# Final-norm tail on the scalar engine: target column of the early Sqrt activation that precedes the row squaring

A Trainium2 kernel in raw Bass, reviewed for correctness before it was run.

## The reference

~~~python
import jax, jax.numpy as jnp
from jax import lax
import numpy as np
D_MODEL = 1024
BATCH = 1
SEQ = 256
DEPTH = 1
DEC_BATCH = 8
DEC_SEQ = 1
PAST_LEN = 2048
PAGE_SIZE = 128
D_RNN = D_MODEL
RNN_HEADS = 16
RNN_BLOCK = D_RNN // RNN_HEADS
CONV_W = 4
RG_C = 8.0
SSD_EXPAND = 2
D_INNER = SSD_EXPAND * D_MODEL
SSD_HEAD_DIM = 64
SSD_HEADS = D_INNER // SSD_HEAD_DIM
SSD_GROUPS = 4
HEADS_PER_GROUP = SSD_HEADS // SSD_GROUPS
D_STATE = 128
SSD_CONV_DIM = D_INNER + 2 * SSD_GROUPS * D_STATE
CHUNK = 128
N_EXPERTS = 32
TOP_K = 4
D_EXPERT = D_MODEL
SWIGLU_LIMIT = 7.0
SWIGLU_ALPHA = 1.702
EXPERT_BLOCK = 128
EPS = 1e-6
IN_SPLITS = (D_RNN,
             2 * D_RNN,
             2 * D_RNN + D_INNER,
             2 * D_RNN + D_INNER + SSD_CONV_DIM,
             2 * D_RNN + D_INNER + SSD_CONV_DIM + SSD_HEADS,
             2 * D_RNN + D_INNER + SSD_CONV_DIM + SSD_HEADS + D_MODEL)
N_IN = IN_SPLITS[-1] + D_MODEL
kernel_name = 'hybrid_rglru_ssd_moe_step'
def rmsnorm(x, g):
    xf = x.astype(jnp.float32)
    y = xf * lax.rsqrt(jnp.mean(xf * xf, axis=-1, keepdims=True) + EPS)
    return (y * g.astype(jnp.float32)).astype(x.dtype)
def causal_conv(x, buf, w, b):
    xx = jnp.concatenate([buf.astype(x.dtype), x], axis=1)
    c = x.shape[-1]
    y = lax.conv_general_dilated(xx, w[:, None, :].astype(x.dtype), window_strides=(1,), padding='VALID',
                                 dimension_numbers=('NWC', 'WIO', 'NWC'), feature_group_count=c)
    return y + b.astype(x.dtype), xx[:, -(CONV_W - 1):].astype(buf.dtype)
def rg_lru(x, h0, w_rg, b_rg, w_ig, b_ig, lam):
    bsz, L, _ = x.shape
    xb = x.reshape(bsz, L, RNN_HEADS, RNN_BLOCK)
    r = jax.nn.sigmoid(jnp.einsum('blhi,hij->blhj', xb, w_rg) + b_rg).reshape(bsz, L, D_RNN)
    i = jax.nn.sigmoid(jnp.einsum('blhi,hij->blhj', xb, w_ig) + b_ig).reshape(bsz, L, D_RNN)
    log_a = (-RG_C * r.astype(jnp.float32)) * jax.nn.softplus(-lam.astype(jnp.float32))
    a = jnp.exp(log_a)
    mult = jnp.sqrt(-jnp.expm1(2.0 * log_a))
    bt = mult * (i * x).astype(jnp.float32)
    def combine(lhs, rhs):
        a1, b1 = lhs
        a2, b2 = rhs
        return a1 * a2, a2 * b1 + b2
    a_cum, b_cum = lax.associative_scan(combine, (a, bt), axis=1)
    h = a_cum * h0.astype(jnp.float32)[:, None] + b_cum
    return h.astype(x.dtype), h[:, -1].astype(h0.dtype)
def ssd_chunked(x, dt, A, Bm, Cm, s0):
    b, L = x.shape[:2]
    q = min(CHUNK, L)
    nc = -(-L // q)
    pad = nc * q - L
    padf = lambda t: jnp.pad(t, [(0, 0), (0, pad)] + [(0, 0)] * (t.ndim - 2))
    x, dt, Bm, Cm = padf(x), padf(dt), padf(Bm), padf(Cm)
    x = x.reshape(b, nc, q, SSD_GROUPS, HEADS_PER_GROUP, SSD_HEAD_DIM)
    dt = dt.reshape(b, nc, q, SSD_GROUPS, HEADS_PER_GROUP)
    Bm = Bm.reshape(b, nc, q, SSD_GROUPS, D_STATE)
    Cm = Cm.reshape(b, nc, q, SSD_GROUPS, D_STATE)
    a_cum = jnp.cumsum(dt * A.reshape(SSD_GROUPS, HEADS_PER_GROUP), axis=2)
    xdt = x * dt[..., None]
    ac = jnp.moveaxis(a_cum, 2, -1)
    diff = ac[..., :, None] - ac[..., None, :]
    causal = jnp.tril(jnp.ones((q, q), dtype=bool))
    decay = jnp.exp(jnp.where(causal, diff, -jnp.inf))
    cb = jnp.einsum('bcqgn,bckgn->bcgqk', Cm, Bm)
    y_diag = jnp.einsum('bcgqk,bcghqk,bckghp->bcqghp', cb, decay, xdt)
    a_last = a_cum[:, :, -1]
    decay_st = jnp.exp(a_last[:, :, None] - a_cum)
    states = jnp.einsum('bcqgn,bcqgh,bcqghp->bcghpn', Bm, decay_st, xdt)
    def step(carry, inp):
        st, dec = inp
        return carry * dec[..., None, None] + st, carry
    s_init = s0.reshape(b, SSD_GROUPS, HEADS_PER_GROUP, SSD_HEAD_DIM, D_STATE)
    s_fin, prev = lax.scan(step, s_init, (jnp.moveaxis(states, 1, 0), jnp.moveaxis(jnp.exp(a_last), 1, 0)))
    prev = jnp.moveaxis(prev, 0, 1)
    y_off = jnp.einsum('bcqgn,bcghpn,bcqgh->bcqghp', Cm, prev, jnp.exp(a_cum))
    y = (y_diag + y_off).reshape(b, nc * q, SSD_HEADS, SSD_HEAD_DIM)[:, :L]
    return y, s_fin.reshape(b, SSD_HEADS, SSD_HEAD_DIM, D_STATE)
def mixer(u, lru_conv0, lru_h0, ssd_conv0, ssd_s0, w_in, conv_lru_w, conv_lru_b, w_rg, b_rg, w_ig, b_ig,
          lam, w_proj_a, conv_ssd_w, conv_ssd_b, dt_bias, a_log, d_skip, ssd_norm, w_proj_b, w_out):
    b, L, _ = u.shape
    proj = u @ w_in
    lru_x, lru_gate, z, xbc, dt_raw, g_a, g_b = jnp.split(proj, IN_SPLITS, axis=-1)
    xc, lru_conv1 = causal_conv(lru_x, lru_conv0, conv_lru_w, conv_lru_b)
    h, lru_h1 = rg_lru(xc, lru_h0, w_rg, b_rg, w_ig, b_ig, lam)
    branch_a = (jax.nn.gelu(lru_gate) * h) @ w_proj_a
    xbc_c, ssd_conv1 = causal_conv(xbc, ssd_conv0, conv_ssd_w, conv_ssd_b)
    xbc_c = jax.nn.silu(xbc_c).astype(jnp.float32)
    xs, Bm, Cm = jnp.split(xbc_c, [D_INNER, D_INNER + SSD_GROUPS * D_STATE], axis=-1)
    dt = jax.nn.softplus(dt_raw.astype(jnp.float32) + dt_bias.astype(jnp.float32))
    A = -jnp.exp(a_log.astype(jnp.float32))
    xh = xs.reshape(b, L, SSD_HEADS, SSD_HEAD_DIM)
    y, ssd_s1 = ssd_chunked(xh, dt, A, Bm.reshape(b, L, SSD_GROUPS, D_STATE),
                            Cm.reshape(b, L, SSD_GROUPS, D_STATE), ssd_s0.astype(jnp.float32))
    y = y + d_skip.astype(jnp.float32)[:, None] * xh
    y = y.reshape(b, L, D_INNER) * jax.nn.silu(z.astype(jnp.float32))
    yg = y.reshape(b, L, SSD_GROUPS, D_INNER // SSD_GROUPS)
    yg = yg * lax.rsqrt(jnp.mean(yg * yg, axis=-1, keepdims=True) + EPS)
    y = (yg.reshape(b, L, D_INNER) * ssd_norm.astype(jnp.float32)).astype(u.dtype)
    branch_b = y @ w_proj_b
    merged = jax.nn.sigmoid(g_a) * branch_a + jax.nn.sigmoid(g_b) * branch_b
    return merged @ w_out, (lru_conv1, lru_h1, ssd_conv1, ssd_s1.astype(ssd_s0.dtype))
def moe(u, w_router, b_router, w_gate_up, b_gate_up, w_down, b_down):
    b, L, D = u.shape
    xt = u.reshape(-1, D)
    T = xt.shape[0]
    logits = (xt @ w_router + b_router).astype(jnp.float32)
    top_v, top_i = lax.top_k(logits, TOP_K)
    gates = jax.nn.softmax(top_v, axis=-1)
    n_assign = T * TOP_K
    flat_e = top_i.reshape(-1)
    flat_g = gates.reshape(-1)
    flat_tok = jnp.arange(n_assign, dtype=jnp.int32) // TOP_K
    order = jnp.argsort(flat_e)
    sorted_e = flat_e[order]
    counts = jnp.bincount(flat_e, length=N_EXPERTS)
    padded = (counts + EXPERT_BLOCK - 1) // EXPERT_BLOCK * EXPERT_BLOCK
    pend = jnp.cumsum(padded)
    pstart = pend - padded
    ustart = jnp.cumsum(counts) - counts
    dest = pstart[sorted_e] + jnp.arange(n_assign) - ustart[sorted_e]
    n_blocks = -(-n_assign // EXPERT_BLOCK) + N_EXPERTS
    n_rows = n_blocks * EXPERT_BLOCK
    row_tok = jnp.zeros((n_rows,), jnp.int32).at[dest].set(flat_tok[order])
    row_g = jnp.zeros((n_rows,), jnp.float32).at[dest].set(flat_g[order])
    block_e = jnp.minimum(jnp.searchsorted(pend, jnp.arange(n_blocks) * EXPERT_BLOCK, side='right'),
                          N_EXPERTS - 1)
    xr = xt[row_tok].reshape(n_blocks, EXPERT_BLOCK, D)
    def expert_block(args):
        xb, e = args
        gu = xb @ w_gate_up[e] + b_gate_up[e]
        gate, up = gu[:, :D_EXPERT], gu[:, D_EXPERT:]
        gate = jnp.minimum(gate, SWIGLU_LIMIT)
        up = jnp.clip(up, -SWIGLU_LIMIT, SWIGLU_LIMIT)
        act = (up + 1.0) * (gate * jax.nn.sigmoid(SWIGLU_ALPHA * gate))
        return act @ w_down[e] + b_down[e]
    yr = lax.map(expert_block, (xr, block_e)).reshape(n_rows, D)
    y = jnp.zeros((T, D), jnp.float32).at[row_tok].add(yr.astype(jnp.float32) * row_g[:, None])
    return y.astype(u.dtype).reshape(b, L, D)
def setup_inputs(seed: int = 0) -> dict:
    key = jax.random.key(seed)
    ks = iter(jax.random.split(key, 40))
    f32 = jnp.float32
    nrm = lambda shape, scale: jax.random.normal(next(ks), shape, f32) * scale
    s = jax.random.uniform(next(ks), (DEPTH, D_RNN), f32, 0.9, 0.999) ** (1.0 / RG_C)
    lam = jnp.log(s) - jnp.log1p(-s)
    dt0 = jnp.exp(jax.random.uniform(next(ks), (DEPTH, SSD_HEADS), f32, float(np.log(1e-3)), float(np.log(1e-1))))
    dt_bias = dt0 + jnp.log(-jnp.expm1(-dt0))
    a_log = jnp.log(jax.random.uniform(next(ks), (DEPTH, SSD_HEADS), f32, 1.0, 16.0))
    return {
        'x_prompt': nrm((BATCH, SEQ, D_MODEL), 1.0),
        'x_sample': nrm((DEC_BATCH, DEC_SEQ, D_MODEL), 1.0),
        'state_lru_conv': nrm((DEPTH, DEC_BATCH, CONV_W - 1, D_RNN), 1.0),
        'state_lru_h': nrm((DEPTH, DEC_BATCH, D_RNN), 0.5),
        'state_ssd_conv': nrm((DEPTH, DEC_BATCH, CONV_W - 1, SSD_CONV_DIM), 1.0),
        'state_ssd': nrm((DEPTH, DEC_BATCH, SSD_HEADS, SSD_HEAD_DIM, D_STATE), 0.1),
        'norm_mix': 1.0 + nrm((DEPTH, D_MODEL), 0.02),
        'w_in': nrm((DEPTH, D_MODEL, N_IN), D_MODEL ** -0.5),
        'conv_lru_w': nrm((DEPTH, CONV_W, D_RNN), CONV_W ** -0.5),
        'conv_lru_b': nrm((DEPTH, D_RNN), 0.01),
        'w_rg': nrm((DEPTH, RNN_HEADS, RNN_BLOCK, RNN_BLOCK), RNN_BLOCK ** -0.5),
        'b_rg': nrm((DEPTH, RNN_HEADS, RNN_BLOCK), 0.01),
        'w_ig': nrm((DEPTH, RNN_HEADS, RNN_BLOCK, RNN_BLOCK), RNN_BLOCK ** -0.5),
        'b_ig': nrm((DEPTH, RNN_HEADS, RNN_BLOCK), 0.01),
        'lam': lam,
        'w_proj_a': nrm((DEPTH, D_RNN, D_MODEL), D_RNN ** -0.5),
        'conv_ssd_w': nrm((DEPTH, CONV_W, SSD_CONV_DIM), CONV_W ** -0.5),
        'conv_ssd_b': nrm((DEPTH, SSD_CONV_DIM), 0.01),
        'dt_bias': dt_bias,
        'a_log': a_log,
        'd_skip': 1.0 + nrm((DEPTH, SSD_HEADS), 0.02),
        'ssd_norm': 1.0 + nrm((DEPTH, D_INNER), 0.02),
        'w_proj_b': nrm((DEPTH, D_INNER, D_MODEL), D_INNER ** -0.5),
        'w_out': nrm((DEPTH, D_MODEL, D_MODEL), D_MODEL ** -0.5),
        'norm_ffn': 1.0 + nrm((DEPTH, D_MODEL), 0.02),
        'w_router': nrm((DEPTH, D_MODEL, N_EXPERTS), D_MODEL ** -0.5),
        'b_router': nrm((DEPTH, N_EXPERTS), 0.01),
        'w_gate_up': nrm((DEPTH, N_EXPERTS, D_MODEL, 2 * D_EXPERT), D_MODEL ** -0.5),
        'b_gate_up': nrm((DEPTH, N_EXPERTS, 2 * D_EXPERT), 0.01),
        'w_down': nrm((DEPTH, N_EXPERTS, D_EXPERT, D_MODEL), D_EXPERT ** -0.5),
        'b_down': nrm((DEPTH, N_EXPERTS, D_MODEL), 0.01),
        'norm_final': 1.0 + nrm((D_MODEL,), 0.02),
    }
def reference(x_prompt, x_sample, state_lru_conv, state_lru_h, state_ssd_conv, state_ssd,
              norm_mix, w_in, conv_lru_w, conv_lru_b, w_rg, b_rg, w_ig, b_ig, lam, w_proj_a,
              conv_ssd_w, conv_ssd_b, dt_bias, a_log, d_skip, ssd_norm, w_proj_b, w_out,
              norm_ffn, w_router, b_router, w_gate_up, b_gate_up, w_down, b_down, norm_final):
    bp = x_prompt.shape[0]
    xp, xs = x_prompt, x_sample
    p_lc, p_lh, p_sc, p_ss = [], [], [], []
    s_lc, s_lh, s_sc, s_ss = [], [], [], []
    for l in range(DEPTH):
        mix_p = (w_in[l], conv_lru_w[l], conv_lru_b[l], w_rg[l], b_rg[l], w_ig[l], b_ig[l], lam[l],
                 w_proj_a[l], conv_ssd_w[l], conv_ssd_b[l], dt_bias[l], a_log[l], d_skip[l], ssd_norm[l],
                 w_proj_b[l], w_out[l])
        ffn_p = (w_router[l], b_router[l], w_gate_up[l], b_gate_up[l], w_down[l], b_down[l])
        zero_st = (jnp.zeros((bp, CONV_W - 1, D_RNN), state_lru_conv.dtype),
                   jnp.zeros((bp, D_RNN), state_lru_h.dtype),
                   jnp.zeros((bp, CONV_W - 1, SSD_CONV_DIM), state_ssd_conv.dtype),
                   jnp.zeros((bp, SSD_HEADS, SSD_HEAD_DIM, D_STATE), state_ssd.dtype))
        m, (lc, lh, sc, ss) = mixer(rmsnorm(xp, norm_mix[l]), *zero_st, *mix_p)
        xp = xp + m
        xp = xp + moe(rmsnorm(xp, norm_ffn[l]), *ffn_p)
        p_lc.append(lc); p_lh.append(lh); p_sc.append(sc); p_ss.append(ss)
        m, (lc, lh, sc, ss) = mixer(rmsnorm(xs, norm_mix[l]), state_lru_conv[l], state_lru_h[l],
                                    state_ssd_conv[l], state_ssd[l], *mix_p)
        xs = xs + m
        xs = xs + moe(rmsnorm(xs, norm_ffn[l]), *ffn_p)
        s_lc.append(lc); s_lh.append(lh); s_sc.append(sc); s_ss.append(ss)
    y_prompt = rmsnorm(xp, norm_final)
    y_sample = rmsnorm(xs, norm_final)
    return (y_prompt, y_sample,
            jnp.stack(p_lc), jnp.stack(p_lh), jnp.stack(p_sc), jnp.stack(p_ss),
            jnp.stack(s_lc), jnp.stack(s_lh), jnp.stack(s_sc), jnp.stack(s_ss))
_drawn_inputs = setup_inputs
def setup_inputs(seed=0):
    import zlib
    import numpy as np
    out = dict(_drawn_inputs(seed))
    spreads = {}
    factors = {'b_rg': 26.762, 'b_ig': 7.519, 'b_gate_up': 8.0, 'b_down': 8.0, 'norm_final': 8.352}
    for name, (base, spread) in spreads.items():
        noise = np.random.default_rng([zlib.crc32(name.encode()), seed]).standard_normal(out[name].shape)
        drawn = base * np.exp(spread * noise) if base else spread * noise
        out[name] = __import__('jax').numpy.asarray(drawn.astype(out[name].dtype))
    for name, factor in factors.items():
        out[name] = (out[name] * factor).astype(out[name].dtype)
    return out
~~~

## The kernel before

This version failed with a data race:

~~~text
RaceCondition: Single-core race (core 0)
WRITE(ring) without proper synchronization with prior op WRITE(ring) which is Activation instruction #442, but this WRITE is only synchronized with Activation instructions through #440.
Prior Instruction I-1808 : ACT Activation out=[dt.float32@ring_set:[[24576, 128], [1, 1]]] in=[dt.float32@ones_set:[[128, 128], [1, 1]], 0, 1, 0] func=ActivationFunctionType.Sqrt 
Current Instruction I-1810 : ACT Activation wait:S[fin_sum]>=1 out=[dt.float32@ring_set:[[24576, 128], [1, 512]], dt.float32@conv_set+7232:[[8448, 128], [1, 1]]] in=[dt.float32@conv_set:[[8448, 128], [1, 512]], 0, 1, 0] func=ActivationFunctionType.Square  update:S[sq_sum]++1
~~~

Parts that the change does not touch are left out, as marked.

~~~python
from contextlib import ExitStack
import concourse.bass as bass
from concourse import mybir
from concourse.alu_op_type import AluOpType as ALU
ACT = mybir.ActivationFunctionType
F32 = mybir.dt.float32
U32 = mybir.dt.uint32
I32 = mybir.dt.int32
AXX = mybir.AxisListType.X
P = 128
D = 1024
KT = D // P
TP = 256
TS = 8
NT = TP + TS
CHUNK = 128
CW = 4
HIST = CW - 1
CIN = HIST + TP + CW * TS
S_IN = HIST + TP
HEADS, HD, GROUPS, NS = 32, 64, 4, 128
HPG = HEADS // GROUPS
E, TOPK, SLOTS = 32, 4, 64
MAXP = -(-NT // SLOTS)
EPS = 1e-6
NEG = -1e30
XS, BT, CT, LX = 0, 16, 20, 24
NCONV = 32
GATE, Z, GA, GB, NPLAIN = 0, 8, 24, 32, 40
W_COL = [4096, 5120, 6144, 0, 1024, 2048, 3072, 7200, 8224]
DT_COL = 7168
FILL = (0,), (1,), (2,), (3,), (4,), (5,), (6,), (7,)
SLOT = 2048
NSLOT = 12
MSLOT = 16
ROUND = 2
PAIR = 2 * SLOTS
PAIRS = E // 2
CHUNKS = 24
def build(nc, a):
    with ExitStack() as ctx:
        def sb(name, shape, dt=F32):
            return ctx.enter_context(nc.sbuf_tensor(name, shape, dt))
        def sem(name):
            return ctx.enter_context(nc.semaphore(name))
        ring = sb("ring", [P, NSLOT * SLOT])
        plain_t = sb("plain", [P, NPLAIN * NT])
        conv_t = sb("conv", [P, NCONV * NT])
        xT_t = sb("xT", [P, KT * NT])
        xnT_t = sb("xnT", [P, KT * NT])
        ident = sb("ident", [P, P])
        ones = sb("ones", [P, P])
        before = sb("before", [P, P])
        cmask = sb("cmask", [P, P])
# ... lines 55 to 64 left out
        ex = ex_t[0:HEADS, 0:P].rearrange("p (h c) -> p h c", c=P // HEADS)
        stream = [ring[:, s * SLOT:(s + 1) * SLOT] for s in range(NSLOT)]
        stream += [ex_t[:, :], plain_t[:, GB * NT:GB * NT + SLOT], conv_t[:, 3 * D:3 * D + SLOT], xnT_t[:, 0:SLOT]]
        A0 = 4 * SLOT
        def arena(start, size):
            return ring[:, A0 + start:A0 + start + size]
        cin = arena(0, NCONV * CIN).rearrange("p (t n) -> p t n", n=CIN)
        T0 = NCONV * CIN
# ... lines 73 to 125 left out
        rows_out = u_tok
        squares = ring[:, 0:3 * D].rearrange("p (t d) -> p t d", t=3)
        at = [6 * D]
        def scratch(*shape):
# ... lines 130 to 153 left out
        ROWS = (P, P, TS)
        ac_dram = nc.dram_tensor("ac_dram", [HEADS, TP], F32, kind="Internal").ap()
        x_dram = nc.dram_tensor("x_dram", [HEADS * HD, TS], F32, kind="Internal").ap()
        y_dram = nc.dram_tensor("y_dram", [HEADS * HD, TS], F32, kind="Internal").ap()
        bc_dram = nc.dram_tensor("bc_dram", [TS, 2 * GROUPS * NS], F32, kind="Internal").ap()
        ps = [ctx.enter_context(nc.psum_tensor(f"bank{i}", [P, 512], F32)) for i in range(8)]
# ... lines 160 to 196 left out
        S = {name: sem(name) for name in names}
# ... lines 198 to 318 left out
        def _(pool):
            link = linker(pool, pool_step)
            nc.gpsimd.memset(ones[:, :], 1.0)
            link(nc.gpsimd.memset(ident[:, :], 0.0))
            nc.gpsimd.affine_select(out=ident[:, :], in_=ident[:, :], compare_op=ALU.not_equal, fill=1.0,
# ... lines 324 to 401 left out
        def _(act):
# ... lines 403 to 414 left out
            act.wait_ge(emptied["s"], nth["ss0"] + 1)
            nc.scalar.activation(rstd[:, 0, :], rstd[:, 0, :], ACT.Sqrt).then_inc(S["rms_ready"], 1)
            act.wait_ge(S["lam_abs"], 1)
            nc.scalar.activation(lt[1], lt[1], ACT.Exp, scale=-1.0).then_inc(S["lam_exp"], 1)
# ... lines 419 to 432 left out
            nc.scalar.activation(dtw[1], dtw[1], ACT.Exp, scale=-1.0).then_inc(S["dt_exp"], 1)
            take_tiles(LX, LX + 4)
            act.wait_ge(S["conv_done"], 1)
            for t in range(0, LX, 8):
                nc.scalar.activation(conv[:, t:t + 8, :], conv[:, t:t + 8, :], ACT.Silu).then_inc(S["silu_done"], 1)
                take_tiles(LX + 4 + t // 4, LX + 6 + t // 4)
            act.wait_ge(S["wdec_in"], 1)
            nc.scalar.activation(wdec, wdec, ACT.Exp).then_inc(S["wdec_exp"], 1)
            take_tiles(34, 40)
            for q in range(8):
                b = take_bank(act, f"ho{q}")
                nc.scalar.copy(hist_out[0:35, 512 * q:512 * q + 512], b[0:35, :]).then_inc(emptied["s"], 1)
            act.wait_ge(emptied["s"], nth["ho7"] + 1)
            act.dma_start(a["out_4"][0, 0], hist_out[0:3, 0:3072]).then_inc(S["hist_stored"], 16)
            act.dma_start(a["out_8"][0, :, 2, :], hist_out[27:35, 0:3072]).then_inc(S["hist_stored"], 16)
            act.dma_start(a["out_2"][0, 0], hist_out[0:3, 3072:4096]).then_inc(S["hist_stored"], 16)
            act.dma_start(a["out_6"][0, :, 2, :], hist_out[27:35, 3072:4096]).then_inc(S["hist_stored"], 16)
            act.dma_start(a["out_8"][0, :, 0:2, :], a["state_ssd_conv"][0, :, 1:3, :]).then_inc(S["hist_stored"], 16)
            act.dma_start(a["out_6"][0, :, 0:2, :], a["state_lru_conv"][0, :, 1:3, :]).then_inc(S["hist_stored"], 16)
            act.wait_ge(S["conv_done"], 2)
            for c in range(2):
                b = take_bank(act, f"bt{c}")
                nc.scalar.copy(b_tok[:, c].rearrange("p g n -> p (g n)"), b[:, :]).then_inc(emptied["s"], 1)
            for c in range(2):
                b = take_bank(act, f"cb{c}")
                nc.scalar.copy(cb[:, c].rearrange("p g n -> p (g n)"), b[:, :]).then_inc(emptied["s"], 1)
            for w in range(2):
                b = take_bank(act, f"bc{w}")
                nc.scalar.copy(bc_rows[0:TS, 512 * w:512 * w + 512], b[0:TS, :]).then_inc(emptied["s"], 1)
            act.wait_ge(emptied["s"], nth["bc1"] + 1)
            act.dma_start(bc_dram[:, :], bc_rows[0:TS, :]).then_inc(S["bc_stored"], 16)
            for t in range(KT):
                b = take_bank(act, f"rg{t}")
                nc.scalar.activation(lru[0][:, t, :], b[:, 0:NT], ACT.Sigmoid, bias=b_rg[:, t:t + 1]).then_inc(emptied["s"], 1)
                b = take_bank(act, f"ig{t}")
                nc.scalar.activation(lru[1][:, t, :], b[:, 0:NT], ACT.Sigmoid, bias=b_ig[:, t:t + 1]).then_inc(emptied["s"], 1)
            act.wait_ge(emptied["s"], nth["ig7"] + 1)
            for t in range(KT):
                ins = nc.scalar.activation(lru[2][:, t, :], lru[0][:, t, :], ACT.Exp, scale=sp8n[:, t:t + 1])
            ins.then_inc(S["a_ready"], 1)
            act.wait_ge(S["a_ready"], 1)
            for t in range(KT):
                ins = nc.scalar.activation(lru[0][:, t, :], lru[0][:, t, :], ACT.Tanh, scale=sp4[:, t:t + 1])
            ins.then_inc(S["u_ready"], 1)
            act.wait_ge(S["hist_stored"], 96)
            take_tiles(40, 41)
            act.wait_ge(S["u_ready"], 1)
            nc.scalar.activation(lru[0], lru[0], ACT.Sqrt).then_inc(S["sqrt_done"], 1)
            take_tiles(41, 42)
            nc.scalar.activation(plain[:, GATE:GATE + 8, :], plain[:, GATE:GATE + 8, :], ACT.Gelu_apprx_tanh).then_inc(S["sqrt_done"], 1)
            act.wait_ge(S["smp_ready"], 1)
            nc.scalar.activation(da_s, da_s, ACT.Exp).then_inc(S["da_exp"], 1)
            take_tiles(42, 48)
            for q in range(2):
                b = take_bank(act, f"hl{q}")
                nc.scalar.copy(h_out_t[0:9, 512 * q:512 * q + 512], b[0:9, :]).then_inc(emptied["s"], 1)
            act.wait_ge(emptied["s"], nth["hl1"] + 1)
            act.dma_start(a["out_3"][0], h_out_t[0:1, :]).then_inc(S["hl_stored"], 16)
            act.dma_start(a["out_7"][0], h_out_t[1:9, :]).then_inc(S["hl_stored"], 16)
            for g in range(GROUPS):
                b = take_bank(act, f"s0{g}")
                nc.scalar.copy(s0T[:, 512 * g:512 * g + 512], b[:, :]).then_inc(emptied["s"], 1)
                b = take_bank(act, f"fs{g}")
                if g >= 2:
                    act.wait_ge(S[f"fs_stored{g % 2}"], 16)
                nc.scalar.copy(fin_st[:, g % 2].rearrange("p t n -> p (t n)"), b[:, :]).then_inc(emptied["s"], 1)
                act.wait_ge(emptied["s"], nth[f"fs{g}"] + 1)
                act.dma_start(a["out_5"][0, 0].rearrange("(g t h) q n -> g (h q) t n", t=4, h=2)[g], fin_st[:, g % 2]).then_inc(S[f"fs_stored{g % 2}"], 16)
            def decay_since_start(g):
                act.wait_ge(c_spread[g % 2], 16 * (g // 2) + 16)
                nc.scalar.activation(c_dec[g % 2], c_dec[g % 2], ACT.Exp).then_inc(S["cdec_exp"], 1)
            def decay_between(i):
                act.wait_ge(S["dec_in"], i + 1)
                nc.scalar.activation(m_dec[i % 2], m_dec[i % 2], ACT.Exp).then_inc(S["dec_exp"], 1)
            def load_bc(half):
                for g in range(GROUPS):
                    src = bc_dram[4 * half:4 * half + 4, :].rearrange("b (w g n) -> g b w n", w=2, g=GROUPS)[g]
                    act.dma_start(bc[half][32 * g:32 * g + 32], src.unsqueeze(0).to_broadcast([32, 4, 2, NS])).then_inc(bc_landed[half], 16)
            act.wait_ge(S["bc_stored"], 16)
            load_bc(0)
            decay_between(0)
            for i in range(2 * GROUPS):
                for t in FILL[i]:
                    take_tiles(48 + t, 49 + t)
                if i + 1 >= GROUPS and i + 1 < 2 * GROUPS:
                    decay_since_start(i + 1 - GROUPS)
                if i + 1 < 2 * GROUPS:
                    decay_between(i + 1)
            act.wait_ge(filled, index["y13"] + 1)
            load_bc(1)
            take_tiles(48 + sum(map(len, FILL)), 56)
            act.wait_ge(S["acc_emptied"], 56)
            nc.scalar.activation(plain[:, Z:Z + 16, :], plain[:, Z:Z + 16, :], ACT.Silu).then_inc(S["z_silu"], 1)
            act.wait_ge(S["hl_stored"], 32)
            take_tiles(56, 72)
            act.wait_ge(S["acc_emptied"], 72)
            nc.scalar.activation(plain[:, GA:GA + 16, :], plain[:, GA:GA + 16, :], ACT.Sigmoid).then_inc(S["ga_ready"], 1)
            take_tiles(72, 76)
            for g in range(GROUPS):
                act.wait_ge(S["yz_ready"], g + 1)
                nc.scalar.activation(plain[:, Z + 4 * g:Z + 4 * g + 4, :], yT[:, 4 * g:4 * g + 4, :], ACT.Square).then_inc(S["ysq_ready"], 1)
            take_tiles(76, 77)
            for g in range(GROUPS):
                b = take_bank(act, f"gn{g}")
                nc.scalar.activation(rstd[:, g, :], b[:, 0:NT], ACT.Copy, bias=EPS, scale=4.0 / 2048).then_inc(emptied["s"], 1)
            act.wait_ge(emptied["s"], nth["gn3"] + 1)
            nc.scalar.activation(rstd[:, :, :], rstd[:, :, :], ACT.Sqrt).then_inc(S["yrms_ready"], 1)
            take_tiles(77, 80)
            act.dma_start(w_router, a["w_router"][0].rearrange("(k p) e -> p k e", p=P)).then_inc(S["router_loaded"], 16)
            act.dma_start(b_router, a["b_router"].to_broadcast([P, E])).then_inc(S["router_loaded"], 16)
            act.wait_ge(S["acc_ready"], 80)
            for n in range(4):
                act.dma_start(e_bias[E * n:E * n + E, :], a["b_gate_up"][0][:, 512 * n:512 * n + 512]).then_inc(S["bias_loaded"], 16)
            act.dma_start(y_out[0:E, :], a["b_down"][0]).then_inc(S["bias_loaded"], 16)
            b = take_bank(act, "ss1")
            nc.scalar.activation(rstd[:, 0, :], b[:, 0:NT], ACT.Copy, bias=EPS, scale=1.0 / D).then_inc(emptied["s"], 1)
            act.wait_ge(emptied["s"], nth["ss1"] + 1)
            nc.scalar.activation(rstd[:, 0, :], rstd[:, 0, :], ACT.Sqrt).then_inc(S["x1rms_ready"], 1)
            act.dma_start(n_final, a["norm_final"].rearrange("(o d) -> o d", o=1).to_broadcast([P, D])).then_inc(S["final_loaded"], 16)
            def take_rows(w, dst):
                for t, n in enumerate(ROWS):
                    for h in range(2):
                        b = take_bank(act, f"{w}{t}{h}")
                        nc.scalar.copy(dst[0:n, t, 512 * h:512 * h + 512], b[0:n, :]).then_inc(emptied["s"], 1)
            take_rows("u", u_tok)
            act.wait_ge(S["gates_in"], 3)
            for t, n in enumerate(ROWS):
                ins = nc.scalar.activation(gates[0:n, t, :], gates[0:n, t, :], ACT.Exp)
            ins.then_inc(S["gates_exp"], 1)
            act.wait_ge(S["passes_ready"], 1)
            n_passes = act.value_load(passes[0:1, 0:1], min_val=1, max_val=MAXP)
            def take_gathered(g, h):
                act.wait_ge(S["xg_filled"], 2 * g + h + 1)
                nc.scalar.copy(xg[:, 512 * h:512 * h + 512], p_xg[h][:, :]).then_inc(S["xg_ready"], 1)
            def take_turned(g, h):
                act.wait_ge(S["xt_filled"], 2 * g + h + 1)
                nc.scalar.copy(xt[:, 4 * h:4 * h + 4, :].rearrange("p c s -> p (c s)"), p_xt[h][:, :]).then_inc(S["xt_ready"], 1)
            def squash(m):
                act.wait_ge(S["g1_ready"], m + 1)
                nc.scalar.activation(sg, g1, ACT.Sigmoid, scale=1.702).then_inc(S["sg_ready"], 1)
            def take_hidden(m, w):
                act.wait_ge(S["ht_filled"], m + 1)
                nc.scalar.copy(ht[:, w].rearrange("p c s -> p (c s)"), p_ht[:, :]).then_inc(S["ht_ready"], 1)
            def first_tokens(g):
                for h in range(2):
                    take_gathered(g, h)
                for h in range(2):
                    take_turned(g, h)
            act.wait_ge(S["comb_emptied"], 2)
            act.wait_ge(S["bias_loaded"], 80)
            nc.scalar.copy(y_out[:, 0:1], y_out[:, 0:1]).then_inc(S["y_copied"], 1)
            def take_pair(p, q, final):
                i = PAIRS * p + q
                squash(2 * i)
                take_hidden(2 * i, 0)
                act.wait_ge(S["pg_filled"], i + 2)
                nc.scalar.copy(pgt, p_pg[:, 0:NT]).then_inc(S["pgt_ready"], 1)
                squash(2 * i + 1)
                if not final:
                    take_gathered(i + 1, 0)
                    take_gathered(i + 1, 1)
                    take_hidden(2 * i + 1, 1)
                    take_turned(i + 1, 0)
                    take_turned(i + 1, 1)
                    act.wait_ge(S["w_used"], CHUNKS * i + CHUNKS)
                    for h in range(2):
                        ins = nc.scalar.copy(y_out[:, 512 * h:512 * h + 512], p_y[h][:, :])
                    ins.then_inc(S["y_copied"], 1)
                    return
                def take_rest(t):
                    n = ROWS[t]
                    for h in range(2):
                        act.wait_ge(S["x_filled"], 6 * p + 2 * t + h + 1)
                        nc.scalar.copy(x_rest[t][0:n, 512 * h:512 * h + 512], p_rest[t][h][0:n, :]).then_inc(S["x_taken"], 1)
                take_rest(0)
                take_hidden(2 * i + 1, 1)
                take_rest(1)
                take_rest(2)
                act.wait_ge(S["y_half"], p + 1)
                nc.scalar.copy(y_out[:, 0:512], p_y[0][:, :]).then_inc(S["y_half_copied"], 1)
                act.wait_ge(S["w_used"], CHUNKS * i + CHUNKS)
                nc.scalar.copy(y_out[:, 512:D], p_y[1][:, :]).then_inc(S["y_copied"], 1)
            with act.Fori(0, n_passes) as p:
                first_tokens(PAIRS * p)
                with act.If(p < 1):
                    act.wait_ge(S["pg_filled"], 1)
                    nc.scalar.copy(pgt[0:E, :], p_pg[0:E, 0:NT]).then_inc(S["pgt_ready"], 1)
                with act.Fori(0, PAIRS - 1) as q:
                    take_pair(p, q, False)
                take_pair(p, PAIRS - 1, True)
            def square_rows(t):
                n = ROWS[t]
                for h in range(2):
                    act.wait_ge(S["fin_sum"], 2 * t + h + 1)
                    nc.scalar.activation(squares[0:n, t, 512 * h:512 * h + 512], rows_out[0:n, t, 512 * h:512 * h + 512],
                                         ACT.Square, accum_out=ssq_h[0:n, t, h:h + 1]).then_inc(S["sq_sum"], 1)
            def root_rows(t):
                n = ROWS[t]
                act.wait_ge(S["rms_in"], t + 1)
                nc.scalar.activation(ssq[0:n, t:t + 1], ssq[0:n, t:t + 1], ACT.Sqrt).then_inc(S["fin_rms"], 1)
            nc.scalar.activation(squares[:, 0, 0:1], ones[:, 0:1], ACT.Sqrt)
            square_rows(0)
            square_rows(1)
            root_rows(0)
            act.wait_ge(S["scale_ready"], 1)
            nc.scalar.activation(rows_out[:, 0, :], rows_out[:, 0, :], ACT.Copy, scale=ssq[:, 0:1]).then_inc(S["fin_scale"], 1)
            square_rows(2)
            root_rows(1)
            root_rows(2)
        @block.tensor
        def _(pe):
            pe.wait_ge(S["ident_set"], 1)
            def turn(out, src, k):
                return nc.tensor.transpose(out, src, ident[0:k, 0:k])
            pe.wait_ge(S["x_loaded"], 32)
            for k in range(KT):
                b = open_bank(f"x{k}")
                for t in range(3):
                    n = P if t < 2 else TS
                    ins = turn(b[:, P * t:P * t + n], x_rows[0:n, t, P * k:P * k + P], n)
                ins.then_inc(filled, 1)
            def sum_squares(name, sq_of, n, ready, per):
                b = open_bank(name)
                for k in range(n):
                    if per:
                        pe.wait_ge(ready, k + 1)
                    ins = mm(b[:, 0:NT], ones[:, :], sq_of(k), k == 0, k == n - 1)
                ins.then_inc(filled, 1)
            sum_squares("ss0", lambda k: sq[:, k, :], KT, S["squares_ready"], True)
            pe.wait_ge(S["vec_loaded"], 160)
            pe.wait_ge(S["dskip_spread"], 1)
            b = open_bank("vec")
            turn(b[:, 0:120], rows_a[0:120, :], 120)
            turn(b[:, 128:240], rows_b[0:112, :], 112).then_inc(filled, 1)
            pe.wait_ge(S["consts_set"], 1)
            def in_tile(g, t):
                slot, m = t // 2, t % 2
                if m == 0:
                    pe.wait_ge(landed[slot], 16 * g + 16)
                first = isinstance(g, int) and g == t == 0
                if not first:
                    pe.wait_ge(S["acc_emptied"], 8 * g + t - 1)
                for k in range(KT):
                    w = stream[slot][:, 256 * k + P * m:256 * k + P * m + P]
                    if first:
                        pe.wait_ge(S["xn_ready"], k + 1)
                    ins = mm(ps[m][:, 0:NT], w, xnT[:, k, :], k == 0, k == KT - 1)
                ins.then_inc(S["acc_ready"], 1)
            def in_groups(g0, n):
                if n == 1:
                    for t in range(8):
                        in_tile(g0, t)
                else:
                    with pe.Fori(g0, g0 + n) as g:
                        for t in range(8):
                            in_tile(g, t)
            in_groups(0, 1)
            pe.wait_ge(S["hist_loaded"], 48)
            for q in range(2):
                b = open_bank(f"hist{q}")
                for j in range(16):
                    t = 16 * q + j
                    ins = turn(b[:, 24 * j:24 * j + 24], hist_rows[0:24, P * t:P * t + P], 24)
                ins.then_inc(filled, 1)
            b = open_bank("h0")
            for t in range(KT):
                ins = turn(b[:, TS * t:TS * t + TS], h0_rows[0:TS, P * t:P * t + P], TS)
            ins.then_inc(filled, 1)
            in_groups(1, 2)
            b = open_bank("dt")
            wdt = arena(T0 + 3 * KT * NT, KT * HEADS).rearrange("p (k c) -> p k c", k=KT)
            pe.wait_ge(S["heads_loaded"], 48)
            for k in range(KT):
                ins = mm(b[0:HEADS, 0:NT], wdt[:, k, :], xnT[:, k, :], k == 0, k == KT - 1)
            ins.then_inc(filled, 1)
            in_groups(3, 1)
            pe.wait_ge(S["diag_ready"], 1)
            b = open_bank("tok")
            for w, src in enumerate((dtT, dtT, acT, acT)):
                turn(b[:, HEADS * w:HEADS * w + HEADS], src[:, CHUNK * (w % 2):CHUNK * (w % 2) + CHUNK], HEADS)
            mm(b[:, 128:192], ones[0:HEADS, :], diag, True, True).then_inc(filled, 1)
            in_groups(4, 1)
            for q in range(8):
                b = open_bank(f"ho{q}")
                for j in range(4):
                    ins = turn(b[0:35, P * j:P * j + P], cin[:, 4 * q + j, TP:CIN], P)
                ins.then_inc(filled, 1)
            pe.wait_ge(S["silu_done"], 3)
            for c in range(2):
                for g in range(GROUPS):
                    b = open_bank(f"xs{c}{g}")
                    for j in range(4):
                        ins = turn(b[:, P * j:P * j + P], conv[:, XS + 4 * g + j, CHUNK * c:CHUNK * c + CHUNK], P)
                    ins.then_inc(filled, 1)
            for c in range(2):
                b = open_bank(f"bt{c}")
                for g in range(GROUPS):
                    ins = turn(b[:, P * g:P * g + P], conv[:, BT + g, CHUNK * c:CHUNK * c + CHUNK], P)
                ins.then_inc(filled, 1)
            for c in range(2):
                b = open_bank(f"cb{c}")
                for g in range(GROUPS):
                    w = slice(CHUNK * c, CHUNK * c + CHUNK)
                    ins = mm(b[:, P * g:P * g + P], conv[:, BT + g, w], conv[:, CT + g, w], True, True)
                ins.then_inc(filled, 1)
            pe.wait_ge(S["ex_set"], 1)
            b = open_bank("smp")
            w = ex.rearrange("p h c -> p (h c)")
            mm(b[:, 0:TS], w, dtT[:, TP:NT], True, True)
            mm(b[:, TS:2 * TS], w, acT[:, TP:NT], True, True).then_inc(filled, 1)
            for w in range(2):
                b = open_bank(f"bc{w}")
                for g in range(GROUPS):
                    ins = turn(b[0:TS, P * g:P * g + P], conv[:, BT + 4 * w + g, TP:NT], P)
                ins.then_inc(filled, 1)
            pe.wait_ge(S["gates_loaded"], 64)
            pe.wait_ge(S["conv_done"], 2)
            for t in range(KT):
                for w, n in enumerate(("rg", "ig")):
                    b = open_bank(f"{n}{t}")
                    mm(b[:, 0:NT], gw[:, w, t, :], conv[:, LX + t, :], True, True).then_inc(filled, 1)
            in_groups(5, 1)
            pe.wait_ge(S["h_ready"], 1)
            for q in range(2):
                b = open_bank(f"hl{q}")
                for j in range(4):
                    ins = turn(b[0:9, P * j:P * j + P], conv[:, LX + 4 * q + j, TP - 1:NT], P)
                ins.then_inc(filled, 1)
            for g in range(GROUPS):
                pe.wait_ge(S["xw_ready"], g + 1)
                pe.wait_ge(emptied["s"], nth["bt1"] + 1)
                b = open_bank(f"s0{g}")
                mm(b[:, :], b_tok[:, 0, g, :], xw[g % 2][:, 0].rearrange("p h q -> p (h q)"), True, True).then_inc(filled, 1)
                b = open_bank(f"fs{g}")
                for j in range(4):
                    for c in range(2):
                        ins = mm(b[:, P * j:P * j + P], xw[g % 2][:, 1 + c, 2 * j:2 * j + 2, :].rearrange("p h q -> p (h q)"),
                                 b_tok[:, c, g, :], c == 0, c == 1)
                ins.then_inc(filled, 1)
            def ssd(c):
                for g in range(GROUPS):
                    i = GROUPS * c + g
                    for t in FILL[i]:
                        in_tile(6, t)
                    b = open_bank(f"y{c}{g}")
                    pe.wait_ge(S["m_ready"], i + 1)
                    if c == 1:
                        pe.wait_ge(S["cdec_ready"], g + 1)
                    for h in range(HPG):
                        out = b[64 * (h % 2):64 * (h % 2) + 64, P * (h // 2):P * (h // 2) + P]
                        ins = mm(out, xd[:, c, HPG * g + h, :], m_dec[i % 2][:, h, :], True, c == 0)
                        if c == 1:
                            ins = mm(out, s0T[:, HD * (HPG * g + h):HD * (HPG * g + h) + HD], c_dec[g % 2][:, h, :], False, True)
                    ins.then_inc(filled, 1)
            ssd(0)
            ssd(1)
            for t in range(sum(map(len, FILL)), 8):
                in_tile(6, t)
            in_groups(7, 1)
            in_groups(8, 1)
            def project(g0, k_tiles, x_of, tiles0, first=0, end=8, ready=None):
                per = 16 // k_tiles
                for t in range(first, end):
                    c, m = t // per, t % per
                    s, n = c % 4, tiles0 + t
                    if m == 0:
                        pe.wait_ge(landed[s], 16 * (g0 + c // 4) + 16)
                    if n < 10:
                        pe.wait_ge(S["acc_emptied"], 72 + n - 1)
                    else:
                        pe.wait_ge(S["acc2_emptied"], n - 9)
                    for k in range(k_tiles):
                        if t == 0 and ready:
                            pe.wait_ge(ready, k + 1)
                        width = SLOT // k_tiles
                        w = stream[s][:, width * k + P * m:width * k + P * m + P]
                        ins = mm(ps[n % 2][:, 0:NT], w, x_of(k), k == 0, k == k_tiles - 1)
                    ins.then_inc(S["acc_ready"], 1)
            pe.wait_ge(S["gated_ready"], 1)
            project(9, KT, lambda k: plain[:, GATE + k, :], 0, 0, 5)
            for g in range(GROUPS):
                pe.wait_ge(S["ysq_ready"], g + 1)
                sum_squares(f"gn{g}", lambda k: plain[:, Z + 4 * g + k, :], 4, None, False)
            project(9, KT, lambda k: plain[:, GATE + k, :], 0, 5, 8)
            project(10, 16, lambda k: yT[:, k, :], 8, ready=S["y_final"])
            project(12, KT, lambda k: plain[:, GA + k, :], 16, ready=S["merged_ready"])
            sum_squares("ss1", lambda k: conv[:, k, :], KT, S["x1_sq"], True)
            def turn_rows(w, src):
                for t, n in enumerate(ROWS):
                    for h in range(2):
                        b = open_bank(f"{w}{t}{h}")
                        for j in range(4):
                            ins = turn(b[0:n, P * j:P * j + P], src[:, 4 * h + j, P * t:P * t + n], P)
                        ins.then_inc(filled, 1)
            pe.wait_ge(S["router_loaded"], 32)
            b = open_bank("logits")
            for t, n in enumerate(ROWS):
                for k in range(KT):
                    if t == 0:
                        pe.wait_ge(S["u2_ready"], k + 1)
                    ins = mm(b[0:n, E * t:E * t + E], xnT[:, k, P * t:P * t + n], w_router[:, k, :], k == 0, k == KT - 1)
# ... lines 834 to 837 left out
            mm(b[:, 0:E], before[:, :], mark[:, 0, :], True, True)
            mm(b[:, E:2 * E], ones[:, :], mark[:, 0, :], True, False)
            mm(b[:, E:2 * E], before[:, :], mark[:, 1, :], False, True)
            mm(b[0:TS, 2 * E:3 * E], ones[:, 0:TS], mark[:, 0, :], True, False)
            mm(b[0:TS, 2 * E:3 * E], ones[:, 0:TS], mark[:, 1, :], False, False)
            mm(b[0:TS, 2 * E:3 * E], before[0:TS, 0:TS], mark[0:TS, 2, :], False, True)
            mm(b[:, 3 * E:4 * E], ones[:, :], mark[:, 0, :], True, False)
            mm(b[:, 3 * E:4 * E], ones[:, :], mark[:, 1, :], False, False)
            mm(b[:, 3 * E:4 * E], ones[0:TS, :], mark[0:TS, 2, :], False, True).then_inc(filled, 1)
            pe.wait_ge(S["passes_ready"], 1)
            n_passes = pe.value_load(passes[0:1, 0:1], min_val=1, max_val=MAXP)
# ... lines 849 to 989 left out
        def _(dve):
            link = linker(dve, dve_step)
            V = nc.vector
# ... lines 993 to 1073 left out
            for c in range(2):
                w = slice(CHUNK * c, CHUNK * c + CHUNK)
                link(V.tensor_tensor_scan(acT[:, w], ones[0:HEADS, 0:CHUNK], daT[:, w], 0.0, ALU.mult, ALU.add))
            link(V.tensor_copy(acT[:, TP:NT], daT[:, TP:NT]))
            for c in range(2):
# ... lines 1079 to 1332 left out
_INS = ['x_prompt', 'x_sample', 'state_lru_conv', 'state_lru_h', 'state_ssd_conv', 'state_ssd', 'norm_mix', 'w_in',
# ... lines 1334 to 1336 left out
_CONV = 3072
_OUTS = [(1, TP, D), (TS, 1, D), (1, 1, HIST, D), (1, 1, D), (1, 1, HIST, _CONV), (1, 1, HEADS, HD, NS),
         (1, TS, HIST, D), (1, TS, D), (1, TS, HIST, _CONV), (1, TS, HEADS, HD, NS)]
def kernel(**inputs):
# ... lines 1341 to 1346 left out
    for name in _INS:
        x = _np.ascontiguousarray(inputs[name])
        arrays[f"in_{name}"] = x
        args[name] = nc.dram_tensor(f"in_{name}", x.shape, _mybir.dt.from_np(x.dtype), kind="ExternalInput").ap()
    for i, shape in enumerate(_OUTS):
        args[f"out_{i}"] = nc.dram_tensor(f"out_{i}", shape, _mybir.dt.float32, kind="ExternalOutput").ap()
# ... lines 1353 to 1356 left out
~~~

## The change

After the expert loop the scalar engine squares each output row half with a running sum, then takes the root for the final RMS norm. A throwaway `Sqrt` on a column of `ones` is issued first, so that the activation table for the root is loaded while the engine would otherwise wait for the last sums. Its result is never used. This version sends that result to the ring column just past the `squares` area, so it shares no bytes with the squares written next.

~~~diff
--- before.py
+++ after.py
@@ -629,9 +629,9 @@
             def root_rows(t):
                 n = ROWS[t]
                 act.wait_ge(S["rms_in"], t + 1)
                 nc.scalar.activation(ssq[0:n, t:t + 1], ssq[0:n, t:t + 1], ACT.Sqrt).then_inc(S["fin_rms"], 1)
-            nc.scalar.activation(squares[:, 0, 0:1], ones[:, 0:1], ACT.Sqrt)
+            nc.scalar.activation(ring[:, 3 * D:3 * D + 1], ones[:, 0:1], ACT.Sqrt)
             square_rows(0)
             square_rows(1)
             root_rows(0)
             act.wait_ge(S["scale_ready"], 1)
~~~

## The check

The check is the build for the chip, then a run in the instruction-level simulator with its race detector on. The run must end, and the outputs must be finite and agree with the reference within bounds. The ways it can end:

A. it passes
B. a data race: two accesses to the same memory (SBUF, PSUM or DRAM) that nothing orders, a PSUM bank conflict among them
C. a semaphore race: a wait that different increments can meet, or an increment or clear that is not ordered with a wait and can change what the wait sees
D. deadlock or hang: instructions wait on each other for ever, whether the build finds the cycle, the simulator stops, or the run times out
E. NaN or inf turns up in an output or on the way
F. wrong values: finite, but they differ from the reference by more than the check allows
G. a read of memory that was never written or still holds another tile's data, or an access out of bounds
H. the build refuses the kernel: no space, an operand or instruction that the hardware rules do not allow, or a check of the builder such as low-precision accumulation
I. the chip stops the program with an error

## The review, before the run

**The reported race.** The old dummy wrote `squares[:, 0, 0:1]`, which is ring column 0. The first `square_rows(0)` instruction writes ring columns 0 to 511. Nothing made ACT wait for its own earlier write, because `fin_sum` comes from DVE work independent of the dummy.

The new target is `ring[:, 3 * D:3 * D + 1]`, column 3072. `squares` is `ring[:, 0:3 * D]`, columns 0 to 3071. The last write, t=2 and h=1, covers 2560 to 3071. The overlap is gone for all six squares, and no later visible instruction touches column 3072.

**Column 3072 against the weight stream (least trust).** The whole ring is 12 slots of 2048, all used for expert weights. The dummy moves from slot 0 to the upper half of slot 1 (2048 to 4095), so PE reads and weight DMAs of slot 1 must be finished.
- Each pair has 24 chunks: per expert, 8 slots of gate/up and 4 of down. With 16 slots, a two-pair round is 48 chunks, exactly three turns.
- If chunks take slots in turn, slot 1 is last used by chunk 33 of the round, well before the final chunk.
- ACT ends every pass with `act.wait_ge(S["w_used"], CHUNKS * i + CHUNKS)`. For q=15 this is 384·(p+1), every chunk up to that pass.
- That orders all PE weight reads before the dummy. The DMA writes come before those reads, provided PE waits on them in the omitted loop.
- A prefetch past the last pass would break this, but it would threaten slot 0 as well. The old dummy wrote slot 0, and the first report named only its clash with Square. `square_rows(2)` also needs slot 1 to be free.

**Other tenants of the ring.** The report places `rows_out` at `conv_set` offset 0 and `ssq_h` at `conv_set+7232`. The scratch that starts at `6 * D` therefore appears to be in `conv_t`, not in the ring. `x_rest` is written in every pass before that pass's last `w_used` wait, while weights still occupy the ring, so it should live elsewhere. Omitted lines 130 to 153 keep this from being certain.

**The input.** `ones[:, 0:1]` is unchanged, and the old instruction already read it in the simulator. It is fully written by the memset, and Sqrt of 1 is finite.

**Remaining tail, not reached by the earlier run.**
- The six squares write disjoint ring ranges and distinct `ssq_h` columns. `fin_sum` thresholds are 1 to 6, and `sq_sum` rises six times.
- `root_rows(t)` waits for `rms_in` t+1 before rewriting `ssq` in place, and raises `fin_rms` three times.
- The in-place scaling of `rows_out[:, 0, :]` follows `act.wait_ge(S["scale_ready"], 1)`. If DVE makes that from `fin_rms`, and `rms_in` from `sq_sum`, ACT's own earlier reads of row 0 are ordered through DVE.
- ACT needs `scale_ready` before `square_rows(2)`, so DVE must not wait for `sq_sum` of 5 before raising it. The DVE side is omitted, and the edit does not alter it.

**Semaphores and deadlock.** The edit adds and removes no wait or increment. The dummy needs no increment, since its result has no reader or later writer.

**Build and operands.** The output is a `[128, 1]` fp32 slice inside a 24576-column tensor, the same shape as before. Alignment and bounds are fine.

**Numerics.** The dummy feeds nothing. The Trainium skill page "ScalarE: Activation LUTs" describes tables loaded as sets, with about 2.7 µs per switch; this instruction only moves that cost earlier. The output values do not depend on it.

The remaining doubt is the unseen DVE and DMA tail, and whether another buffer sits at ring column 3072. The visible evidence closes the changed line.

Chances: A 0.86, B 0.07, C 0.01, D 0.02, E 0.005, F 0.02, G 0.005, H 0.005, I 0.005.

Forecast: A.

## The result

The version passed the check.

## Why

The earlier run names the fault. The dummy `Sqrt`, I-1808, wrote one column of ring at offset 0. I-1810, the first `Square`, wrote ring columns 0 to 511. I-1810 waited only for `fin_sum` >= 1, and the report says this synchronised it with ACT instructions "only" through #440, while the dummy was #442. Both writes come from one engine, yet the detector did not take program order as an ordering of the two.

**The changed address.** `squares = ring[:, 0:3 * D]` covers columns 0 to 3071. The new target `ring[:, 3 * D:3 * D + 1]` is column 3072. For `t` = 2 and `h` = 1, `square_rows` writes offset 2·1024 + 512 onward, which is 2560 to 3071 on 8 partitions. The first column past `squares` is therefore 3072, and the two areas no longer share a byte. A target anywhere in columns 0 to 511 would still overlap the first `Square` write that the report names (column 0 is the earlier run; the others were not run).

**The previous owner of that column.** `SLOT` is 2048, so column 3072 lies in slot 1 (2048 to 4095), an area that also carries streamed weights. The last pass ends on ACT with `act.wait_ge(S["w_used"], CHUNKS * i + CHUNKS)`, followed only by the second half copy of `y_out`. With `i` = 16p + 15 the threshold is 24·(16p + 16) = 384(p + 1), every chunk through that pass. If `w_used` counts finished PE use of chunks in order, PE has read slot 1 for the last time before the dummy is issued. Weights fetched beyond the last pass into slot 1 could have left an access in flight (not run). The old run stopped at I-1810 without reporting the dummy against earlier owners of slot 0. For slot 1 the passing run is the evidence.

**The new column afterwards.** The printed ACT code after the dummy touches `squares`, `rows_out`, `ssq_h` and `ssq`. The report places the first `rows_out` operand and `ssq_h` in `conv_set`, not in the ring. The place of `ssq` and the later vector and DMA accesses are in lines left out. No printed later access is seen to meet column 3072, and the detector asked for no completion semaphore on the dummy.

**Counts and values.** The edit adds and removes no wait or increment. The six `Square` instructions still wait for `fin_sum` values 1 to 6 and raise `sq_sum` six times. The three roots still raise `fin_rms` three times. The dummy's result has no printed reader, so the six squares and the row sums do not depend on it.

**The rest of the tail.** The earlier run stopped at the first square, so it says nothing about what follows it. The pass covers that: the in-place scaling of `rows_out[:, 0, :]` after `scale_ready`, the later squares and roots, and the final outputs.

The evidence does not settle which lines release slot 1, because the weight loader and the vector side are left out. It also does not show what the dummy gains in time: no timing is printed, and no version without it was run.

## On a chip

The pass shows ordering and values in the simulator, but not whether the early `Sqrt` hides a table load, for which no run shows a timing. The Trainium skill's page "ScalarE: Activation LUTs" puts a switch to another table set at about 2.7 µs and gives the square root a loose error budget, so both the benefit and the accuracy of the roots remain to be measured on a chip.

## The review in hindsight

The review was right. The deciding step was the range arithmetic: "`squares` is `ring[:, 0:3 * D]`, columns 0 to 3071", with the dummy at 3072 and the last square ending at 3071. It did not stop at the removed overlap. It asked who owned column 3072 before, placed it in slot 1, and found the `w_used` threshold of 384·(p+1) that ACT passes before the dummy.

The argument from slot 0 was also fair: the earlier run had reached I-1810 without a report of the old dummy against streamed weights, though it stopped there and could not show a later access. It supports slot 1 only indirectly, and the review kept the condition on the omitted loader in view. Its remaining 0.07 for a race matched lines that could not be read.

## What to carry to other kernels

When an instruction's result is never read, its write still counts: the race report here was between a throwaway write and a later write of the same engine. Moving such a write to bytes that the later write does not cover removes that overlap without a semaphore, but check the new address in both directions: who used those bytes before and which wait closes that use, and who writes them afterwards. Work out the last column of the neighbouring area with numbers, since the address chosen here is exactly one past it.
